# A change to a kernel

A Trainium2 kernel in raw Bass. Each change is traced through the code before it is run; then its result is given, and at the end why.

## The inputs

From the reference program:

~~~python
D_MODEL = 1024
BATCH = 1
SEQ = 256
DEPTH = 2
CHUNK = 64
Q_BLOCK = 128
EPS = 1e-6
ML_HEADS = 4
ML_HD = 256
ML_W = ML_HEADS * ML_HD
ML_CONV = 4
GLA_HEADS = 4
GLA_DK = 64
GLA_DV = 128
GLA_WK = GLA_HEADS * GLA_DK
GLA_W = GLA_HEADS * GLA_DV
GLA_RANK = 16
GLA_TAU = 16.0
DSA_HEADS = 4
DSA_HD = 128
DSA_W = DSA_HEADS * DSA_HD
IDX_HEADS = 8
IDX_DIM = 64
TOPK_MAX = 256
REL_BUCKETS = 32
REL_MAX_DIST = 128
D_MIX = ML_W + GLA_W + DSA_W
COLUMN_LAYOUT = (
    ('ml_q', ML_W), ('ml_k', ML_W), ('ml_v', ML_W), ('ml_o', ML_W), ('ml_z', ML_W),
    ('ml_i', ML_HEADS), ('ml_f', ML_HEADS),
    ('gla_q', GLA_WK), ('gla_k', GLA_WK), ('gla_v', GLA_W), ('gla_a', GLA_RANK), ('gla_r', GLA_W),
    ('dsa_q', DSA_W), ('dsa_k', DSA_W), ('dsa_v', DSA_W), ('dsa_z', DSA_W),
    ('idx_q', IDX_HEADS * IDX_DIM), ('idx_k', IDX_DIM), ('idx_w', IDX_HEADS),
)
N_IN = sum(width for _, width in COLUMN_LAYOUT)
DEPTH_2 = 1
D_FF = 2816
A_HEADS = 8
A_HEAD_DIM = 64
def setup_inputs(seed=0):
    out = dict(first_inputs(seed))
    for name, value in second_inputs(seed + 1).items():
        if name != "x":
            out[name + "_2"] = value
    return out
def setup_inputs(seed=0):
    import zlib
    import numpy as np
    out = dict(_drawn_inputs(seed))
    spreads = {}
    factors = {'ml_conv_b': 6.504,
     'ml_b_i': 64.0,
     'ml_norm_g': 4.247,
     'gla_b_a': 8.0,
     'gla_norm_g': 6.184,
     'dsa_q_g': 8.0,
     'dsa_k_g': 8.0,
     'rel_bias': 3.843,
     'ffn1_norm_2': 3.202,
     'mix_norm_2': 3.166,
     'gmlp_ln_g_2': 8.0,
     'gmlp_ln_b_2': 51.002,
     'gmlp_b_s_2': 4.285,
     'b_gate_2': 8.0,
     'ffn2_norm_2': 3.488}
    for name, (base, spread) in spreads.items():
        noise = np.random.default_rng([zlib.crc32(name.encode()), seed]).standard_normal(out[name].shape)
        drawn = base * np.exp(spread * noise) if base else spread * noise
        out[name] = jnp.asarray(drawn.astype(out[name].dtype))
    for name, factor in factors.items():
        out[name] = (out[name] * factor).astype(out[name].dtype)
    return out
~~~

## The kernel

This version passes the check below. Parts that the changes do not touch are left out, as marked.

~~~python
from contextlib import ExitStack
import numpy as np
import concourse.bass as bass
from concourse import mybir
F32 = mybir.dt.float32
F32R = mybir.dt.float32r
I32 = mybir.dt.int32
ALU = mybir.AluOpType
ACT = mybir.ActivationFunctionType
AX_X = mybir.AxisListType.X
P = 128
D = 1024
T = 256
KT = D // P
LAYERS = 2
EPS = 1e-6
RAW = 5
RING = 5
SLOT = 1024
R_IK, R_IQ, R_DQ, R_DK, R_GQ, R_GK, R_GV, R_DV = 1, 2, 6, 8, 10, 12, 14, 16
R_MQ, R_MV, R_DZ, R_GR, R_MO, R_MZ, R_END = 18, 34, 38, 42, 46, 54, 62
DQ_SLOT = 6
MQ_SLOT = 26
GATED = R_END - R_DZ
IN_SLOTS, OUT_SLOTS = 74, 16
EARLY, M_EARLY = 6, 8
AWAKE = 4
BIAS_AT = 28
LAYER_SLOTS = IN_SLOTS + OUT_SLOTS
# ... lines 30 to 54 left out
    return r + 1 if r < 8 else 12 if r < 10 else 16 if r < 12 else r + 5
def m_results_at(p):
    return [r for r in range(32) if m_slots(r) == p + 1]
# ... lines 58 to 64 stand in the diff
        if p < EARLY + 2:
            return p == 3
        return p >= 54 and p % 3 == 0
    if FFN1_AT <= p < MIX_AT or p >= FFN2_AT:
# ... lines 69 to 74 stand in the diff
C_SEL = C_LEV + (LEVELS - 1) * P
C_CAUS = C_SEL + 4 * P
C_END = C_CAUS + 3 * P
HOT = 384
YS = 4
V_G, V_MG, V_GG, V_DQ, V_DK, V_GAINS = 0, 8, 16, 20, 21, 22
V_CW, V_CB, V_GB, V_BI, V_BF, V_WA = 22, 86, 102, 104, 105, 106
V_END = V_WA + 256
# ... lines 83 to 99 left out
def build(nc, d, out):
    ctx = ExitStack()
    with ctx:
# ... lines 103 to 106 left out
        raw = sb("raw", [P, RAW, SLOT])
        ring = sb("ring", [P, RING, 2, SLOT], F32R)
        const = sb("const", [P, C_END])
        par = sb("par", [P, V_WA])
# ... lines 111 to 119 left out
        rms = sb("rms", [P, 1024])
        iw = sb("iw", [P, 2, 8])
        aT = sb("aT", [P, 2, 4])
        ik = sb("ik", [P, T])
# ... lines 124 to 146 left out
        wa = rden[:, :]
# ... lines 148 to 150 left out
        rows = mq[:, 6, :]
# ... lines 152 to 159 left out
        gate = gat[:, :].rearrange("p (r t) -> p r t", r=6)
        G_I, G_F, G_E, G_CUM, G_M, G_FM = range(6)
        G_LF, G_A = G_F, G_I
        iq = mq[:, 0:4, :]
# ... lines 164 to 181 left out
        ps = [ctx.enter_context(nc.psum_tensor(f"ps{b}", [P, 512], F32)) for b in range(8)]
# ... lines 183 to 190 left out
        bias_rows = nc.dram_tensor("bias_rows", [4, P, HOT], F32)
        ident = const[:, C_ID:C_ID + P]
        ones = const[:, C_ONE:C_ONE + P]
        tri = const[:, C_TRI:C_TRI + P]
        names = """g_in const_in par_in par2_in rb_in bias_ps bias_sb bias_out bias_in pads hi y_hi y_lo x_f x_hi b_hi b_lo rest_in tap
        dve_steps act_steps pool_steps slots_used evac gated
        sq ssq var0 rms0 u_hi u_lo early xs_free sq_sum rms_last last_f x_g ffn_t ffn_u x_lo gatef gateln arow gateT gateT_ev iwT iwT_ev rows dec_d dec_e dec_m emr_in
        gl_ps gl_x gl_abs gl_ln gl_cum lev_d lev_e lev_q lev_k lev_ps lev_ev levx_ev
        gout gout_ev gsq gssq gvar grms idx_ps idx_relu idx_used pen
        dsq dvar drms k_scaled q_fac tokT dqk_in rows_hi rows_lo bias_r pick_in wa_in dl_ps dl dl_max dl_e dl_p dT dT_ev dpv dpv_ev
        conv_out conv_e mqk_in ms mp mnum num_ev den den_sq hsq hssq hvar hrms
        sum_out x_new ffn_e ffn_h a_ps a_max a_e a_p a_T a_T_ev a_pv a_pv_ev
        at_done m_pads wT_in wT_cut ln_in ge_t ge_e ge_done ln_v ln_r vln sg sg_done mo_e merged stored""".split()
        S = {n: sem(n) for n in names}
# ... lines 205 to 210 stand in the diff
        @block.sync
        def _(sp):
            def fetch(g, slot):
                p = g % LAYER_SLOTS
                if g < FFN1_AT and DQ_SLOT <= p < DQ_SLOT + 8:
                    first, q = slot - (p - DQ_SLOT) % 4, (p - DQ_SLOT) % 4
                    src = d["w"][first:first + 4, :, 2 * P * q:2 * P * (q + 1)].rearrange("j p n -> p j n")
                    sp.dma_start(raw[:, g % RAW, :].rearrange("p (j n) -> p j n", j=4), src)\
                        .then_inc(slot_in[g % RAW], 16)
                else:
                    sp.dma_start(raw[:, g % RAW, :], d["w"][slot]).then_inc(slot_in[g % RAW], 16)
            sp.dma_start(par[:, V_G:V_MG], d["par"][0][:, V_G:V_MG]).then_inc(S["g_in"], 16)
            fetch(0, 0)
            sp.dma_start(x[:, 4:KT, :], d["x"][:, 4:KT, :]).then_inc(x_in[1], 16)
            for g in range(1, RAW):
                fetch(g, g)
            sp.dma_start(const[:, C_LEV:], d["const"][:, C_LEV:]).then_inc(S["rest_in"], 16)
            sp.dma_start(par2[:], d["par2"]).then_inc(S["par2_in"], 16)
# ... lines 229 to 235 stand in the diff
                if g < FFN1_AT:
                    p = g % LAYER_SLOTS
                    return g + 4 if 50 <= p < 54 else g - 4 if 54 <= p < 58 else g
# ... lines 239 to 242 left out
            def load_bias(it):
                sp.wait_ge(S["bias_out"], 16)
                sp.wait_ge(S["dvar"], it * 2 + 1)
                for u, (h0, nh, n, first) in enumerate(((0, 4, P, T - 1), (0, 2, T, P - 1), (2, 2, T, P - 1))):
                    src = bass.AP(bias_rows, h0 * P * HOT + first, [[HOT - 1, P], [P * HOT, nh], [1, n]])
                    sp.dma_start(biasm[:, u, :].rearrange("p (h n) -> p h n", h=nh), src)\
                        .then_inc(S["bias_in"], 16)
            for g in range(RAW, TOTAL_SLOTS):
# ... lines 251 to 254 left out
                sp.wait_ge(lo[g % RAW], g // RAW)
                fetch(g, stored_at(g))
            for k in range(0, KT, 2):
                if k < KT - 2:
                    sp.wait_ge(S["x_f"], FINAL_AT + k // 2 + 1)
                    if k == KT - 4:
                        sp.wait_ge(S["last_f"], 1)
                else:
                    sp.wait_ge(S["last_f"], 2)
                sp.dma_start(out[:, k:k + 2, :], xn[:, k:k + 2, :]).then_inc(S["stored"], 16)
            sp.wait_ge(S["stored"], 16 * (KT // 2))
        @block.gpsimd
        def _(pool):
            step = Steps(pool, S["pool_steps"])
            def split(p, reg=0, per=0):
# ... lines 270 to 275 stand in the diff
                                                  ring[:, g % RING, 0, part].bitcast(F32), ALU.subtract)
                        if a == 0:
                            step(last)
                    last.then_inc(lo[g % RAW], 1)
# ... lines 280 to 282 left out
            pool.memset(wa[:], 0.0).then_inc(S["pads"], 1)
# ... lines 284 to 288 left out
            pool.tensor_tensor(rb_r[32:64, :], rb[32:64, :], rb_hi[32:64, :].bitcast(F32), ALU.subtract)\
# ... lines 290 to 294 left out
            for it in range(LAYERS):
# ... lines 296 to 300 left out
                def level_keys(lv):
# ... lines 302 to 305 left out
                    def first(ap):
# ... lines 307 to 314 left out
                def clear_rows():
                    pool.wait_ge(S["slots_used"], it * LAYER_SLOTS + 1)
# ... lines 317 to 344 left out
            pool.tensor_tensor(xn[:, KT - 3, :], xn[:, KT - 3, :], rms[:, 0:T], ALU.mult).then_inc(S["last_f"], 1)
# ... lines 346 to 348 left out
        def _(act):
# ... lines 350 to 357 left out
            def inverse_root(n, v, r, ready, count, done):
                act.wait_ge(ready, count)
                step(act.activation(r, v, ACT.Ln))
                act.activation(r, r, ACT.Exp, scale=-0.5).then_inc(done, 1)
            def root(v, r, ready, count, done):
                act.wait_ge(ready, count)
                act.activation(r, v, ACT.Sqrt).then_inc(done, 1)
            def split(p, reg=0, per=0):
                g = p + RING
# ... lines 367 to 373 stand in the diff
                    act.activation(ps[3][:, :] if b == 0 and not last else sqs[:, b * 512:(b + 1) * 512],
                                   x[:, 2 * b:2 * b + 2, :].rearrange("p a t -> p (a t)"), ACT.Square)\
                        .then_inc(S["sq"], 1)
            def early(n, g, col, ks=range(KT)):
                for k in ks:
# ... lines 379 to 382 left out
                    act.activation(xs[:, k, 0, :], x[:, k, :], ACT.Identity, scale=g[:, col + k:col + k + 1])\
                        .then_inc(S["u_hi"], 1)
            def factor(n):
                inverse_root(n, var_ps, rms[:, 0:T], S["var0"], n + 1, S["rms0"])
            def norm(n, g, col, used):
                for k in range(KT):
# ... lines 389 to 391 left out
                    else:
                        act.wait_ge(S["slots_used"], used)
# ... lines 394 to 400 left out
            split(-RING + 1)
            act.dma_start(par[:, V_MG:], d["par"][0][:, V_MG:V_WA]).then_inc(S["par_in"], 16)
            split(-RING + 2)
            squares(0)
            split(-RING + 3)
            for h in range(4):
                act.wait_ge(S["bias_ps"], h + 1)
                act.activation(relu4[:, h, :], ps[4 + h][:, 0:HOT], ACT.Copy, scale=-1.0).then_inc(S["bias_sb"], 1)
            act.wait_ge(S["bias_sb"], 4)
            act.dma_start(bias_rows.ap().rearrange("h p n -> p h n"), relu4).then_inc(S["bias_out"], 16)
            for p in range(-RING + 4, 0):
                split(p)
            for it in range(LAYERS):
# ... lines 414 to 421 stand in the diff
                    act.sem_inc(S["evac"], 1)
                def evacuate(r):
                    act.wait_ge(S["slots_used"], it * LAYER_SLOTS + slots_until(r))
                    src = ps[r % 4]
                    if r < R_GQ:
                        ins = act.activation(dtok[:, r - R_DQ, :], src[:, :], ACT.Copy)
                    elif r < R_GK:
                        ins = act.activation(gq[:, r - R_GQ, :], src[:, 0:T], ACT.Copy, scale=0.125)
                    elif r < R_GV:
                        ins = act.activation(gk[:, r - R_GK, :], src[:, 0:T], ACT.Copy)
                    elif r < R_DV:
                        ins = act.activation(gv[:, r - R_GV, :], src[:, :], ACT.Copy)
                    elif r < R_MQ:
                        ins = act.activation(dv[:, r - R_DV, :], src[:, :], ACT.Copy)
                    elif r < R_MV:
# ... lines 437 to 439 left out
                        ins = act.activation(ca[:, m % 2, :], src[:, 0:T], ACT.Identity,
                                             scale=par[:, V_CW + 4 * m + 3:V_CW + 4 * m + 4],
                                             bias=par[:, V_CB + m:V_CB + m + 1])
# ... lines 443 to 447 left out
                    else:
                        m = r - R_DZ
                        if R_MO <= r < R_MZ:
                            dst = src[:, T:2 * T]
                        else:
                            dst = ex[:, m % 4, :]
# ... lines 454 to 457 left out
                def gate_softplus():
                    act.wait_ge(S["gatef"], it + 1)
                    step(act.activation(gate[0:4, G_E, :], gate[0:4, G_E, :], ACT.Exp, scale=-1.0))
                    act.activation(gate[0:4, G_E, :], gate[0:4, G_E, :], ACT.Ln, bias=1.0).then_inc(S["gateln"], 1)
                def index_relu(p):
                    for e in range(2):
                        act.wait_ge(S["idx_ps"], it * 8 + 2 * p + e + 1)
                        bank = ps[4 + 2 * (p % 2) + e]
                        act.activation(bank[:, 0:384], bank[:, 0:384], ACT.Relu).then_inc(S["idx_relu"], 1)
# ... lines 467 to 472 left out
                def forget_softplus():
                    act.wait_ge(S["gl_abs"], it + 1)
                    step(act.activation(gs[:, 1, :], gs[:, 1, :], ACT.Exp, scale=-1.0))
                    act.activation(gs[:, 1, :], gs[:, 1, :], ACT.Ln, bias=1.0).then_inc(S["gl_ln"], 1)
                def decay_top(h):
                    act.wait_ge(S["rows"], it * 4 + h + 1)
# ... lines 479 to 482 left out
                def level_exp(lv):
# ... lines 484 to 486 left out
                    n, half = 1 << lv, 1 << (lv - 1)
                    dst = gs[:, 2, :].rearrange("p (m n) -> p m n", n=n)
                    src = gs[:, 1, :].rearrange("p (m n) -> p m n", n=n)
# ... lines 490 to 492 left out
                def across():
                    act.wait_ge(S["lev_ps"], it * (LEVELS + 1) + LEVELS + 1)
                    for e in range(2):
                        act.activation(gax[:, e, :, :].rearrange("p a t -> p (a t)"), ps[6 + e][:, 0:T],
                                       ACT.Copy).then_inc(S["levx_ev"], 1)
# ... lines 498 to 508 left out
                def dsa_across(w, c):
                    act.wait_ge(S["tokT"], it * 4 + 2 * w + c + 1)
                    dst = dqk[:, 4 * w + 2 * c:4 * w + 2 * c + 2, :].rearrange("p a t -> p (a t)")
# ... lines 512 to 537 left out
                def dsa_exp(u):
                    act.wait_ge(S["dl_max"], it * 3 + u + 1)
                    for q in range(4 if u == 0 else 2):
                        n = P if u == 0 else T
                        c = q if u == 0 else 2 + 2 * u + q
                        ins = act.activation(lg[:, u, q * n:(q + 1) * n], lg[:, u, q * n:(q + 1) * n], ACT.Exp, scale=-1.0,
                                             bias=lmin[:, c:c + 1], accum_out=lsum[:, c:c + 1])
# ... lines 545 to 678 left out
            def m_evacuate(r):
                done = MIX_AT + (r + 1 if r < 8 else 12 if r < 10 else 16 if r < 12 else r + 5)
                act.wait_ge(S["slots_used"], done)
                src = ps[r % 4]
# ... lines 683 to 691 left out
                else:
                    c, dst = r - 16, mq if r < 24 else dqk
                    ins = act.activation(dst[:, c % 8, :], src[:, 0:T], ACT.Tanh, scale=0.5,
                                         bias=gains2[:, U_B + c:U_B + c + 1])
                ins.then_inc(S["evac"], 1)
            def softmax_exp(h):
                act.wait_ge(S["a_max"], h + 1)
                for a, b, c in ((0, P, 2 * (h % 2)), (P, 3 * P, 2 * (h % 2) + 1)):
                    ins = act.activation(lg[:, h % 2, a:b], lg[:, h % 2, a:b], ACT.Exp, scale=-1.0,
                                         bias=lmin[:, c:c + 1], accum_out=lsum[:, c:c + 1])
                ins.then_inc(S["a_e"], 1)
            def turned(h):
# ... lines 704 to 706 left out
                act.activation(pml[:, h % 2, :], ps[7][:, 0:384], ACT.Copy).then_inc(S["a_T_ev"], 1)
# ... lines 708 to 714 left out
            def branch_hi(k):
# ... lines 716 to 720 left out
                act.activation(branch(k, 0), branch_in(k), ACT.Copy).then_inc(S["b_hi"], 1)
# ... lines 722 to 739 left out
            for r in range(M_EARLY):
                act.wait_ge(S["early"], LAYERS * EARLY + r + 1)
# ... lines 742 to 751 left out
            def merged(n):
                act.wait_ge(S["merged"], n + 1)
                if n >= YS:
                    act.wait_ge(S["slots_used"], MIX_OUT_AT + n - YS + 1)
                act.activation(ys[:, n % YS, 0, :], mq[:, n, :], ACT.Copy).then_inc(S["y_hi"], 1)
# ... lines 757 to 777 left out
        def _(dve):
            step = Steps(dve, S["dve_steps"])
            tt, ts, stt = dve.tensor_tensor, dve.tensor_scalar, dve.scalar_tensor_tensor
            def flat(ap):
                return ap.rearrange("p a t -> p (a t)")
            def refine(v, r):
                step(tt(v, v, r, ALU.mult))
                step(tt(v, v, r, ALU.mult))
                step(stt(r, v, -3.0, r, ALU.add, ALU.mult))
            def mean_square(dst, src, n, done):
                ts(dst, src, 1.0 / n, EPS, ALU.mult, ALU.add).then_inc(done, 1)
            def split(p, reg=0, per=0):
# ... lines 790 to 795 stand in the diff
                for k in ks:
                    dve.wait_ge(S["u_hi"], n * KT + (k + 1))
                    if first and k % 2 == 0:
                        dve.wait_ge(x_in[k // 4], 16)
                        dve.sem_inc(S["x_new"], 1)
                    stt(xs[:, k, 1, :], x[:, k, :], g[:, col + k:col + k + 1], xs[:, k, 0, :].bitcast(F32),
                        ALU.mult, ALU.subtract).then_inc(S["u_lo"], 1)
# ... lines 803 to 820 left out
            def times_factor(dst, bank, scale):
                n = dst.shape[0]
                return stt(dst, ps[bank][0:n, 0:T], -0.5 * scale, rms[0:n, 0:T], ALU.mult, ALU.mult)\
                    .then_inc(S["early"], 1)
# ... lines 825 to 833 left out
            def norm_lo(n, g, col):
                for k in range(KT):
                    dve.wait_ge(S["x_hi"], n * KT + (k // 2 * 2 + 2))
                    stt(xs[:, k, 1, :], xn_ps(k), g[:, col + k:col + k + 1], xs[:, k, 0, :].bitcast(F32),
                        ALU.mult, ALU.subtract).then_inc(S["x_lo"], 1)
            def split_y(src, at, count):
                dve.wait_ge(S["y_hi"], count)
                tt(ys[:, at, 1, :], src, ys[:, at, 0, :].bitcast(F32), ALU.subtract).then_inc(S["y_lo"], 1)
            def update_x(n, slots, by):
                for b in range(4):
                    if b < 3:
                        dve.wait_ge(S["sum_out"], n * 3 + b + 1)
                    else:
                        dve.wait_ge(S["slots_used"], slots)
                    dst = flat(x[:, 2 * b:2 * b + 2, :])
                    ins = stt(dst, ps[4 + b][:, :], by, dst, ALU.mult, ALU.add)
# ... lines 850 to 852 left out
            dve.wait_ge(S["g_in"], 16)
            step(ts(gains[:, V_G:V_MG], par[:, V_G:V_MG], -0.5, None, ALU.mult))
            early_lo(0, par, V_G, True, range(4))
# ... lines 856 to 861 stand in the diff
            ts(gains2[:, U_B:U_END], par2[:, U_B:U_END], 0.5, None, ALU.mult)
            dve.wait_ge(S["rest_in"], 16)
            for a in (0, 32):
# ... lines 865 to 868 left out
            for it in range(LAYERS):
                def rows_lo():
                    dve.wait_ge(S["rows_hi"], it * 2 + 2)
                    rows2 = gate[0:4, G_M:G_FM + 1, :].rearrange("p r t -> p (r t)")
                    tt(rows_r[32:36, :], rows2, rows_r[0:4, :].bitcast(F32), ALU.subtract).then_inc(S["rows_lo"], 1)
# ... lines 874 to 880 left out
                def gate_abs():
                    evacuated(0)
                    stt(gate[0:4, G_E, :], gate[0:4, G_F, :], -1.0, gate[0:4, G_F, :], ALU.mult, ALU.max).then_inc(S["gatef"], 1)
                def gate_scan():
# ... lines 885 to 888 left out
                    tt(gate[0:4, G_A, :], gate[0:4, G_I, :], gate[0:4, G_CUM, :], ALU.subtract).then_inc(S["arow"], 1)
# ... lines 890 to 893 left out
                    tt(gate[0:4, G_FM, :], gate[0:4, G_CUM, :], gate[0:4, G_M, :], ALU.add).then_inc(S["arow"], 1)
# ... lines 895 to 904 left out
                def index_sum(p):
                    for e in range(2):
                        h = 2 * p + e
                        dve.wait_ge(S["idx_relu"], it * 8 + h + 1)
                        for k, (a, b) in enumerate(((0, P), (P, 3 * P))):
                            src, w = ps[4 + 2 * (p % 2) + e][:, a:b], iw[:, k, h:h + 1]
# ... lines 911 to 919 left out
                def forget_abs():
                    dve.wait_ge(S["gl_x"], it + 1)
                    stt(gs[:, 1, :], gs[:, 0, :], -1.0, gs[:, 0, :], ALU.mult, ALU.max).then_inc(S["gl_abs"], 1)
# ... lines 923 to 963 left out
                def level_distance(lv):
                    n, half = 1 << lv, 1 << (lv - 1)
# ... lines 966 to 972 left out
                def level_queries(lv):
# ... lines 974 to 977 left out
                    def second(ap):
# ... lines 979 to 981 left out
                def level_take(lv):
                    if lv == 0:
                        dve.wait_ge(S["lev_ps"], it * (LEVELS + 1) + 1)
                    n, half = (1 << lv, (1 << lv) // 2) if lv else (P, 0)
# ... lines 986 to 988 left out
                    for e in range(2):
                        src = ps[6 + e][:, :].rearrange("p (a m n) -> p a m n", a=4, n=n)[:, :, :, half:]
                        dst = gat4[:, e, :, :].rearrange("p a (m n) -> p a m n", n=n)[:, :, :, half:]
# ... lines 992 to 1036 left out
                def convolve(m):
                    evacuated(R_MQ + m)
                    w = par[:, V_CW + 4 * m:V_CW + 4 * m + 4]
                    dst = ca[:, m % 2, :]
                    bank = ps[(R_MQ + m) % 4]
# ... lines 1042 to 1053 left out
                def conv_silu(m):
                    dve.wait_ge(S["conv_e"], it * 16 + m + 1)
                    dst = mq[:, m, :] if m < 8 else mk[:, m - 8, :]
                    stt(dst, ps[(R_MQ + m) % 4][:, T:2 * T], 1.0, ca[:, m % 2, :], ALU.add, ALU.mult).then_inc(S["mqk_in"], 1)
# ... lines 1058 to 1062 left out
                def ml_denominator(h):
# ... lines 1064 to 1066 left out
                    stt(e, ps[5][:, 0:T], -1.0, e, ALU.mult, ALU.max).then_inc(S["den"], 1)
# ... lines 1068 to 1110 left out
                        63: [(y_tile, 3)], 64: [(ml_mean, 0)], 65: [(ml_norm, 0)],
                        68: [(ml_mean, 1)], 69: [(ml_norm, 1)]}
                for lv in range(LEVELS):
# ... lines 1114 to 1124 stand in the diff
                    dve.wait_ge(S["bias_sb"], 4)
                factor(it, True)
                for r in range(2):
                    early_result(r)
                for c in range(N_UPDATES):
# ... lines 1130 to 1134 left out
                for p in range(EARLY):
                    split(p, it, LAYER_SLOTS)
# ... lines 1137 to 1161 left out
            def ffn(at, n, h_done, y_done, last):
                def gate(f, slot):
                    dve.wait_ge(S["slots_used"], slot + 1)
                    stt(ex[:, 2 + f % 2, :], ps[2 * (f % 2)][:, 0:T], -0.5, rms[:, 0:T], ALU.mult, ALU.mult)\
                        .then_inc(S["ffn_t"], 1)
                def up(f, slot):
                    dve.wait_ge(S["slots_used"], slot + 1)
# ... lines 1169 to 1230 left out
            def gelu_in(c):
                dve.wait_ge(S["evac"], LAYERS * R_END + (12 if c < 2 else 16))
                src = gv[:, c, :] if c < 2 else flat(y[:, 2 * c - 4:2 * c - 2, :])
# ... lines 1234 to 1237 left out
            def gelu_out(c):
                dve.wait_ge(S["ge_e"], c + 1)
                src = gv[:, c, :] if c < 2 else flat(y[:, 2 * c - 4:2 * c - 2, :])
# ... lines 1241 to 1264 left out
            def spatial(pr):
                dve.wait_ge(S["sg"], pr + 1)
                src = ps[4 + pr][:, 0:T].rearrange("p (c i) -> p c i", c=2)
                b = gat4[:, 0, pr, :].rearrange("p (o i) -> p o i", o=1).broadcast_to((P, 2, P))
                dst = ps[4 + pr][:, T:2 * T]
# ... lines 1270 to 1286 left out
            def early_result(r):
                dve.wait_ge(S["slots_used"], MIX_AT + r + 1)
                if r < 4:
                    if r == 0:
                        dve.wait_ge(S["m_pads"], 4)
                    for e in range(2):
                        rows = slice(64 * e, 64 * e + 64)
                        ins = stt(mq[rows, 2 * r + e, :], ps[r][rows, 0:T], -0.5 * 0.125, rms[rows, 0:T],
                                  ALU.mult, ALU.mult)
                    ins.then_inc(S["early"], 1)
# ... lines 1297 to 1317 left out
            def merge(n):
                dve.wait_ge(S["slots_used"], BRANCH_AT + n + 1)
# ... lines 1320 to 1341 left out
            for k in range(KT - 3):
                ins = stt(xn[:, k, :], x[:, k, :], gains2[:, U_FIN + k:U_FIN + k + 1], rms_ps, ALU.mult, ALU.mult)
# ... lines 1344 to 1346 left out
        def _(pe):
            mm = pe.matmul
            def sum_squares(n):
                if n == 0:
                    pe.wait_ge(S["bias_sb"], 1)
                    pe.wait_ge(S["const_in"], 16)
                pe.wait_ge(S["sq_sum"], n + 1)
                for c in range(2):
# ... lines 1355 to 1369 stand in the diff
                return last
            def around_squares(bank, slot, n):
# ... lines 1372 to 1394 stand in the diff
                              start=start, stop=stop)
                for k in range(KT):
                    ready(k, 0)
                    part(*a, k, 0, 0, start=(k == 0))
                    part(*a, k, 1, 0)
                    part(*b, k, 0, 0, start=(k == 0))
                    part(*b, k, 1, 0)
                for k in range(KT):
                    ready(k, 1)
                    last = part(*a, k, 0, 1, stop=(k == KT - 1))
                last.then_inc(S["slots_used"], 1)
                for k in range(KT):
                    last = part(*b, k, 0, 1, stop=(k == KT - 1))
                last.then_inc(S["slots_used"], 1)
            def value_slot(banks, slot, q, by_tile=False):
# ... lines 1410 to 1418 left out
                last.then_inc(S["slots_used"], 1)
            def sum_slot(slot, at, first, last_one):
# ... lines 1421 to 1428 left out
                ins.then_inc(S["slots_used"], 1)
            def early_ready(n):
                def ready(k, part):
                    if part == 0:
                        pe.wait_ge(S["u_hi"], n * KT + (k + 1))
                    else:
                        pe.wait_ge(S["u_lo"], n * KT + (k + 1))
                return ready
            def norm_ready(n):
                def ready(k, part):
# ... lines 1439 to 1443 left out
            def xs_part(k, part):
                return xs[:, k, part, :]
# ... lines 1446 to 1450 left out
            def keep_awake(count):
                zeros = ke[:, :, :, :].rearrange("p b a t -> p (b a t)")
                pe.wait_ge(S["pads"], 1)
                for _ in range(count):
                    mm(ps[7][:, :], zeros[:, 0:P], zeros[:, 0:512], start=True, stop=True)
            keep_awake(AWAKE)
            for it in range(LAYERS):
                def arrived(j):
                    pe.wait_ge(lo[j % RAW], it * (LAYER_SLOTS // RAW) + (j // RAW + 1))
                def evacuated(r):
                    pe.wait_ge(S["evac"], it * R_END + r + 1)
                def bank_free(r):
                    if r - 4 >= R_DZ:
                        pe.wait_ge(S["gated"], it * GATED + r - 4 - R_DZ + 1)
                    elif R_MQ <= r - 4 < R_MV:
                        pe.wait_ge(S["mqk_in"], it * 16 + r - 4 - R_MQ + 1)
                    elif r - 4 >= EARLY:
                        evacuated(r - 4)
                    elif r >= 4:
                        pe.wait_ge(S["early"], it * EARLY + r - 4 + 1)
                def index_columns():
# ... lines 1472 to 1478 stand in the diff
                    pe.wait_ge(S["arow"], it * 3 + 1)
                    pe.wait_ge(S["idx_used"], it * 4 + 1)
                    for tt in range(2):
                        last = mm(ps[4][:, 384 + 4 * tt:388 + 4 * tt], gate[0:4, G_A, tt * P:(tt + 1) * P],
                                  ident[0:4, 0:4], start=True, stop=True)
                    last.then_inc(S["gateT"], 1)
                def spread_rows(h):
# ... lines 1486 to 1490 left out
                    elif h > 1:
                        pe.wait_ge(S["emr_in"], it * 4 + h - 1)
                        pe.wait_ge(S["dec_d"], it * 4 + h - 1)
                    mm(ps[6 + h % 2][:, :], pick[:, h, :], rows_r, start=True, stop=True).then_inc(S["rows"], 1)
                def index_logits(p):
                    evacuated(R_IQ + 3)
# ... lines 1497 to 1499 left out
                    elif p == 1:
                        pe.wait_ge(S["x_hi"], (it + 1) * KT)
                        pe.wait_ge(S["x_lo"], (it + 1) * KT)
                    else:
# ... lines 1504 to 1518 stand in the diff
                        pe.wait_ge(S["k_scaled"], it + 1)
                    else:
# ... lines 1521 to 1525 left out
                    for e in range(2):
                        for tt in range(2):
                            h = 2 * c + e
                            last = pe.transpose(ps[4][:, (2 * e + tt) * P:(2 * e + tt + 1) * P],
                                                dtok[:, 2 * w + tt, h * P:(h + 1) * P], ident)
                    last.then_inc(S["tokT"], 1)
                def level(lv):
# ... lines 1533 to 1541 left out
                    for tt in range(2) if lv < LEVELS else (0,):
                        for pr in range(2):
                            second = (lambda ap: ap.rearrange("p (m n) -> p m n", n=1 << lv)
# ... lines 1545 to 1547 left out
                            keys = slice(tt * P, (tt + 1) * P)
                            queries = keys if lv < LEVELS else slice(P, T)
                            for e in range(2):
                                rows = slice(64 * e, 64 * e + 64)
# ... lines 1552 to 1659 left out
                for p in range(IN_SLOTS):
                    done = results_at(p)
                    if p in VALUE_SLOTS:
# ... lines 1663 to 1667 left out
                        if r == EARLY:
# ... lines 1669 to 1671 left out
                    else:
# ... lines 1673 to 1675 left out
                            around_squares(2, p, it)
                        elif r > 1:
                            bank_free(r)
                            if r == R_MQ:
                                pe.wait_ge(S["q_fac"], it + 1)
                            arrived(p)
# ... lines 1682 to 1694 stand in the diff
                for i in range(OUT_SLOTS):
                    arrived(IN_SLOTS + i)
                    pe.wait_ge(S["y_lo"], it * OUT_SLOTS + (i + 1))
                    sum_slot(IN_SLOTS + i, i % YS, i == 0, i == OUT_SLOTS - 1)
            def here(n):
                pe.wait_ge(lo[n % RAW], n // RAW + 1)
            def ffn(at, n, h_done, y_done):
                here(at)
                here(at + 1)
                first_two((0, at), (1, at + 1), xs_part, early_ready(n))
# ... lines 1705 to 1707 left out
                tile_product(3, 0, at + 3, xs_part).then_inc(S["slots_used"], 1)
                for f in range(2, FFN_TILES):
# ... lines 1710 to 1715 left out
                    tile_product(2 * (f % 2), 0, slot, xs_part).then_inc(S["slots_used"], 1)
# ... lines 1717 to 1719 left out
                    tile_product(2 * (f % 2) + 1, 0, slot + 1, xs_part).then_inc(S["slots_used"], 1)
# ... lines 1721 to 1786 left out
            for p in range(MIX_IN_SLOTS + GATE_SLOTS):
# ... lines 1788 to 1798 left out
                else:
# ... lines 1800 to 1803 left out
                    elif r > 1:
                        m_bank_free(r)
                        here(slot)
                        tile_product(r % 4, 0, slot, xs_part,
                                     freed=(r == M_EARLY - 1 or r == 31)).then_inc(S["slots_used"], 1)
# ... lines 1809 to 1814 left out
            for n in range(KT):
# ... lines 1816 to 1821 left out
                for g in range(2):
                    last = tile_product(n % 4, g, slot, lambda k, part: branch(4 * g + k, part), range(4), at=4 * g,
                                        ready=(lambda k, part: pe.wait_ge(
# ... lines 1825 to 1839 left out
def bucket(rel):
    half, exact = 16, 8
# ... lines 1842 to 1873 left out
    c, at = {}, 0
# ... lines 1875 to 1877 left out
    rows = np.zeros((D, P), np.float32)
# ... lines 1879 to 1901 left out
    both = in_tiles(np.concatenate([a["w_branch_attn_2"][0], a["w_branch_gmlp_2"][0]], 0))
# ... lines 1903 to 1907 left out
    par = np.zeros((LAYERS + 1, P, V_END), np.float32)
# ... lines 1909 to 1937 left out
~~~

## The check

Each version is built for the chip and then run in the instruction-level simulator with its race detector on. The run must end, and the outputs must be finite and agree with the reference within bounds. A version can fail by a data race, a semaphore race, a deadlock, NaN or inf, wrong values, a read of memory that it has not written, or a refusal by the build. The simulator fills memory that was never written with NaN and refuses most reads of bytes that still belong to an earlier tile. The race detector takes semaphore waits and drains, with what follows from them, as order. Queue order serves between TensorE's matmuls and transposes, except in the row-tile case below; on another engine it does not order a compute instruction's write after an earlier compute instruction's read, whatever the distance. It also counts as data races, when nothing orders them, two engines on one PSUM bank and 32-partition quadrant, reads included; two matmuls from different row tiles of one tiling mode into one bank and quadrant; and two Pool instructions in which different Q7 cores both read or both write the same 16 partitions, the cores being counted from each operand's start partition. A wait on an engine's compute instruction covers its earlier compute instructions. Most reads of SBUF or PSUM bytes last written under another tensor's name are refused, padding included.

## Change 1, to the kernel above

~~~diff
--- before.py
+++ after.py
@@ -58,7 +58,7 @@
 assert slots_until(R_END - 1) == IN_SLOTS and m_slots(31) == MIX_IN_SLOTS + GATE_SLOTS
 def on_vector(p):
     if p < 0:
-        return p in (-RING, -RING + 1)
+        return p in (-RING, -RING + 1, -RING + 2)
     if p < LAYER_SLOTS:
         if p == 8:
             return True
@@ -69,6 +69,16 @@
         f = p - FFN1_AT if p < MIX_AT else p - FFN2_AT
         return f % 2 == 1 and f < FFN_SLOTS - 4
     return p % 3 == 0 and p >= MIX_AT + 5 and p != BRANCH_AT + 6
+ROW_I, ROW_GA, ROW_IW, ROW_F, ROWS = 64, 68, 84, 96, 100
+def shares_ring(p, reg, per):
+    return p in (-RING, 1 - RING) or (per and reg == 0 and p in (LAYER_SLOTS - RING, LAYER_SLOTS - RING + 1))
+def shared_parts(second):
+    if second:
+        return [(lambda t: t[:, :, 0:64], lambda t: t[:, :, 0:64])]
+    halves = lambda t: t.rearrange("p k (j c) -> p k j c", j=2)[:, :, :, 0:4]
+    return [(lambda t: halves(t[:, :, 64:128]), lambda t: halves(t[:, :, 0:64])),
+            (lambda t: t[:, :, ROW_GA:ROW_IW], lambda t: t[:, :, 64:80]),
+            (lambda t: t[:, :, ROW_IW:ROW_F], lambda t: t[:, :, 96:108])]
 LEVELS = 8
 C_ID, C_ONE, C_TRI = 0, P, 2 * P
 C_LEV = 3 * P
@@ -205,6 +215,8 @@
         slot_in = [sem(f"slot_in{s}") for s in range(RAW)]
         lo = [sem(f"lo{s}") for s in range(RAW)]
         x_in = [sem(f"x_in{c}") for c in range(2)]
+        def tiles(slot):
+            return slot.rearrange("p (k c) -> p k c", k=KT)
         def both(r):
             return r.rearrange("p (o t) -> p o t", o=1).broadcast_to((P, 2, T))
         block = ctx.enter_context(nc.Block())
@@ -229,7 +241,7 @@
             def load_forget_weights(it):
                 if it:
                     sp.wait_ge(S["gl_ps"], it)
-                sp.dma_start(wa[64:80, :], d["par"][it][0:16, V_WA:V_END]).then_inc(S["wa_in"], 16)
+                sp.dma_start(wa[ROW_GA:ROW_IW, :], d["par"][it][0:16, V_WA:V_END]).then_inc(S["wa_in"], 16)
             sp.wait_ge(S["pads"], 3)
             load_forget_weights(0)
             def stored_at(g):
@@ -270,6 +282,12 @@
                 g = p + RING
                 if not on_vector(p):
                     pool.wait_ge(S["hi"], reg * per + (g + 1))
+                    if shares_ring(p, reg, per):
+                        for dst, src in shared_parts(g % RAW != 0):
+                            last = pool.tensor_tensor(dst(tiles(ring[:, 0, 1, :])), src(tiles(raw[:, g % RAW, :])),
+                                                      dst(tiles(ring[:, 0, 0, :])).bitcast(F32), ALU.subtract)
+                        last.then_inc(lo[g % RAW], 1)
+                        return
                     for a in range(0, SLOT, SLOT // 2):
                         part = slice(a, a + SLOT // 2)
                         last = pool.tensor_tensor(ring[:, g % RING, 1, part], raw[:, g % RAW, part],
@@ -367,7 +385,12 @@
                 if p >= 0:
                     act.wait_ge(S["slots_used"], reg * per + (p + 1))
                 act.wait_ge(slot_in[g % RAW], reg * (16 * per // RAW) + 16 * (g // RAW + 1))
-                act.activation(ring[:, g % RING, 0, :], raw[:, g % RAW, :], ACT.Copy).then_inc(S["hi"], 1)
+                if shares_ring(p, reg, per):
+                    for dst, src in shared_parts(g % RAW != 0):
+                        ins = act.activation(dst(tiles(ring[:, 0, 0, :])), src(tiles(raw[:, g % RAW, :])), ACT.Copy)
+                else:
+                    ins = act.activation(ring[:, g % RING, 0, :], raw[:, g % RAW, :], ACT.Copy)
+                ins.then_inc(S["hi"], 1)
             def squares(n, last=False):
                 for b in range(4):
                     act.wait_ge(S["x_new"], n * N_UPDATES + (b + 1))
@@ -414,8 +437,8 @@
                 act.wait_ge(S["par_in"], it * 16 + 16)
                 def row_results():
                     act.wait_ge(S["early"], it * EARLY + 1)
-                    act.activation(gate[0:4, G_I, :], rows[0:4, :], ACT.Identity, bias=par[0:4, V_BI:V_BI + 1])
-                    act.activation(gate[0:4, G_F, :], rows[32:36, :], ACT.Identity, bias=par[0:4, V_BF:V_BF + 1])\
+                    act.activation(gate[0:4, G_I, :], rows[ROW_I:ROW_I + 4, :], ACT.Identity, bias=par[0:4, V_BI:V_BI + 1])
+                    act.activation(gate[0:4, G_F, :], rows[ROW_F:ROW_F + 4, :], ACT.Identity, bias=par[0:4, V_BF:V_BF + 1])\
                         .then_inc(S["evac"], 1)
                 def early_result(r):
                     act.wait_ge(S["early"], it * EARLY + r + 1)
@@ -790,6 +813,12 @@
                 g = p + RING
                 if on_vector(p):
                     dve.wait_ge(S["hi"], reg * per + (g + 1))
+                    if shares_ring(p, reg, per):
+                        for dst, src in shared_parts(g % RAW != 0):
+                            ins = tt(dst(tiles(ring[:, 0, 1, :])), src(tiles(raw[:, g % RAW, :])),
+                                     dst(tiles(ring[:, 0, 0, :])).bitcast(F32), ALU.subtract)
+                        ins.then_inc(lo[g % RAW], 1)
+                        return
                     tt(ring[:, g % RING, 1, :], raw[:, g % RAW, :], ring[:, g % RING, 0, :].bitcast(F32),
                        ALU.subtract).then_inc(lo[g % RAW], 1)
             def early_lo(n, g, col, first=False, ks=range(KT)):
@@ -856,6 +885,7 @@
             split(-RING)
             early_lo(0, par, V_G, True, range(4, KT))
             split(-RING + 1)
+            split(-RING + 2)
             add_squares(0)
             dve.wait_ge(S["par2_in"], 16)
             ts(gains2[:, 0:U_GAINS], par2[:, 0:U_GAINS], -0.5, None, ALU.mult)
@@ -1114,11 +1144,12 @@
                     jobs.setdefault(18 + lv, []).insert(0, (level, lv))
                 jobs[18].insert(0, (top, 1))
                 def early_result(r):
-                    dve.wait_ge(S["slots_used"], it * LAYER_SLOTS + (r + 1))
+                    dve.wait_ge(S["slots_used"], it * LAYER_SLOTS + max(r + 1, 2))
                     if r == 0:
-                        times_factor(rows, 0, 1.0)
+                        times_factor(rows[0:ROWS, :], 0, 1.0)
                     elif r < R_IQ:
-                        times_factor(ik[:], r, 1.0)
+                        stt(ik[64:P, :], ps[0][0:64, 0:T], -0.5, rms[0:64, 0:T], ALU.mult, ALU.mult)\
+                            .then_inc(S["early"], 1)
                     else:
                         times_factor(iq[:, r - R_IQ, :], r % 4, 0.125)
                 if it == 0:
@@ -1355,15 +1386,16 @@
                     last = mm(ps[4][:, 0:T], ones, sqs[:, c * T:(c + 1) * T], start=(c == 0), stop=(c == 1))
                 last.then_inc(S["ssq"], 1)
             PARTS = ((0, 0), (0, 1), (1, 0))
-            def tile_product(bank, half, slot, rhs, ks=range(KT), at=0, ready=None, freed=False, first=True, final=True):
+            def tile_product(bank, half, slot, rhs, ks=range(KT), at=0, ready=None, freed=False, first=True, final=True,
+                             m=P):
                 order = [(k, w, x) for k in ks for w, x in PARTS]
                 if ready:
                     order = [(k, w, 0) for k in ks for w in (0, 1)] + [(k, 0, 1) for k in ks]
                 for i, (k, wp, xp) in enumerate(order):
                     if ready and wp == 0:
                         ready(k, xp)
-                    last = mm(ps[bank][:, half * T:(half + 1) * T],
-                              ring[:, slot % RING, wp, (at + k) * P:(at + k + 1) * P], rhs(k, xp),
+                    last = mm(ps[bank][0:m, half * T:(half + 1) * T],
+                              ring[:, slot % RING, wp, (at + k) * P:(at + k) * P + m], rhs(k, xp),
                               start=(first and i == 0), stop=(final and i == len(order) - 1))
                     if freed and (wp, xp) == PARTS[-1] and k < KT - 1:
                         last.then_inc(S["xs_free"], 1)
@@ -1372,23 +1404,20 @@
                 tile_product(bank, 0, slot, xs_part, range(KT // 2), final=False)
                 sum_squares(n)
                 tile_product(bank, 0, slot, xs_part, range(KT // 2, KT), first=False).then_inc(S["slots_used"], 1)
-            def in_turn(slot):
+            def opening():
                 def third(wp, xp):
                     for k in range(KT):
-                        if slot == 0 and wp == 0:
+                        if wp == 0:
                             early_ready(0)(k, xp)
-                        last = mm(ps[slot][:, 0:T], ring[:, slot, wp, k * P:(k + 1) * P], xs_part(k, xp),
-                                  start=(wp == xp and k == 0), stop=((wp, xp) == (slot, 1 - slot) and k == KT - 1))
+                        last = mm(ps[0][0:ROWS, 0:T], ring[:, 0, wp, k * P:k * P + ROWS], xs_part(k, xp),
+                                  start=(wp == xp and k == 0), stop=(xp == 1 and k == KT - 1))
                     return last
-                pe.wait_ge(S["hi"], slot + 1)
+                pe.wait_ge(S["hi"], 2)
                 third(0, 0)
-                if slot:
-                    third(0, 1)
-                pe.wait_ge(lo[slot], 1)
-                last = third(1, 0)
-                if slot == 0:
-                    last = third(0, 1)
-                last.then_inc(S["slots_used"], 1)
+                pe.wait_ge(lo[0], 1)
+                pe.wait_ge(lo[1], 1)
+                third(1, 0)
+                third(0, 1).then_inc(S["slots_used"], 2)
             def first_two(a, b, rhs, ready):
                 def part(bank, slot, k, wp, xp, start=False, stop=False):
                     return mm(ps[bank][:, 0:T], ring[:, slot % RING, wp, k * P:(k + 1) * P], rhs(k, xp),
@@ -1472,7 +1501,7 @@
                     evacuated(0)
                     pe.wait_ge(S["rest_in"], 16)
                     for tt in range(2):
-                        last = mm(ps[4][:, 8 * tt:8 * tt + 8], rows[:, tt * P:(tt + 1) * P], ident[:, 96:104],
+                        last = mm(ps[4][:, 8 * tt:8 * tt + 8], rows[0:ROWS, tt * P:(tt + 1) * P], ident[0:ROWS, ROW_IW:ROW_IW + 8],
                                   start=True, stop=True)
                     last.then_inc(S["iwT"], 1)
                 def gate_columns():
@@ -1504,15 +1533,17 @@
                         pe.wait_ge(S["idx_used"], it * 4 + p - 1)
                     two = ps[4 + 2 * (p % 2)], ps[5 + 2 * (p % 2)]
                     halves = [slice(64 * e, 64 * e + 64) for e in range(2)]
-                    for e, rows in enumerate(halves):
-                        mm(two[e][:, 0:P], iq[rows, p, 0:P], ik[rows, 0:P], start=True, stop=True)
-                    for e, rows in enumerate(halves):
-                        mm(two[e][:, P:3 * P], iq[rows, p, P:T], ik[rows, :],
+                    keys = rows[0:64, :], ik[64:P, :]
+                    for e, half in enumerate(halves):
+                        mm(two[e][:, 0:P], iq[half, p, 0:P], keys[e][:, 0:P], start=True, stop=True)
+                    for e, half in enumerate(halves):
+                        mm(two[e][:, P:3 * P], iq[half, p, P:T], keys[e],
                            start=True, stop=True).then_inc(S["idx_ps"], 1)
                 def forget_gate():
                     pe.wait_ge(S["wa_in"], 16 * it + 16)
                     for c in range(2):
-                        last = mm(ps[5][:, c * T:(c + 1) * T], wa[:, c * P:(c + 1) * P], rows, start=True, stop=True)
+                        last = mm(ps[5][:, c * T:(c + 1) * T], wa[0:ROWS, c * P:(c + 1) * P], rows[0:ROWS, :],
+                                  start=True, stop=True)
                     last.then_inc(S["gl_ps"], 1)
                 def dsa_across(w, c):
                     if w:
@@ -1682,13 +1713,13 @@
                             tile_product(r % 4, 0, p, xs_part, freed=(r == EARLY - 1)).then_inc(S["slots_used"], 1)
                         if r == 1:
                             if it == 0:
-                                in_turn(0)
+                                opening()
                                 bias_product()
-                                in_turn(1)
                             else:
                                 arrived(0)
                                 arrived(1)
-                                first_two((0, 0), (1, 1), xs_part, early_ready(it))
+                                tile_product(0, 0, 0, xs_part, ready=early_ready(it), m=ROWS)\
+                                    .then_inc(S["slots_used"], 2)
                     for job, *which in jobs.get(p, ()):
                         job(*which)
                 pe.wait_ge(S["hvar"], it * 2 + 2)
~~~

### Trace

1. Hunks in order.
 - `on_vector`: p = -3 (g = 2) goes from Pool to VectorE.
 - New `ROW_*` constants, `shares_ring` and `shared_parts`: weight slots 0 and 1 are packed into ring slot 0 (`raw` 0 and 1, `ring[:, 0]`).
 - `tiles`: a [P, 8, 128] view of a slot.
 - Forget weights move to `wa[68:84]`, semaphore `wa_in`.
 - Pool, ACT and DVE `split` get the packed form, with `hi` and `lo`.
 - `row_results` reads `rows` 64:68 and 96:100.
 - DVE gains `split(-RING + 2)`.
 - DVE `early_result` waits for 2 slots. r = 0 writes `rows[0:100]`; r = 1 reads `ps[0][0:64]` into `ik[64:P]`; each increments `early`.
 - `tile_product` gets `m`.
 - `in_turn` becomes `opening`, bank 0 only, `slots_used` +2.
 - `index_columns`, `index_logits` and `forget_gate` use `rows[0:100]`, `rows[0:64]` and `ik[64:P]`.
 - The main loop calls `opening()` or one `tile_product(0, 0, 0, ..., m=ROWS)`, +2.

2. Column packing. `halves` of 64:128 with j=2 gives c=32, so destinations are 64:68 and 96:100, from source 0:4 and 32:36. Then 68:84 comes from 64:80, and 84:96 from 96:108. Slot 1 fills 0:64. The union is 0:100 exactly, which is `ROWS`, and the matmul reads `k * P:k * P + ROWS`. Nothing unwritten is read. Old consumers used `rows[0:4]`, `[32:36]`, `wa[64:80]` and `ident[:, 96:104]`; the new ones, 64, 96, 68:84 and 84:92, match.

3. Operand shapes. The widest packed operand has free dims 8, 2 and 4, three in all, and the Trainium skill's page on DVE scalar operands describes `s3s3d3_tt` as three 3-D patterns. Partitions start at 0 throughout the splits. On Pool each core keeps its own 16 partitions for input and output. For r = 1 the inputs `ps[0][0:64]` and `rms[0:64]` start at partition 0 and the output at 64; only one input is PSUM. ACT starts at 64 and 96. No rule broken.

4. Ring reuse. g = 0 and g = 1 both write `ring[:, 0]`, at disjoint columns. The next writer is p = 0 (g = 5), for which ACT waits `slots_used` >= 1; the count leaps 0 to 2 on the last matmul of `opening`, so every read is finished. For layer 1, p = 85 gives g = 90, ring 0, raw 0; p = 86 gives g = 91, raw 1. ACT waits 86 and 87, and slot 85 was the last user of ring 0, so both are clear. 85 % 3 = 1 and 86 % 3 = 2, so Pool does the low parts. In layer 1, p = 0 waits 91 and gets 92.

5. Can the opening hang? PE needs `hi` >= 2, `u_hi`, `lo[0]`, `lo[1]` and `u_lo` up to 8. DVE runs `split(-RING)`, `early_lo(4..7)`, `split(-RING + 1)`, `split(-RING + 2)` and only then `add_squares(0)`. ACT emits `split(-RING + 2)` before `squares(0)`, so `hi` = 3 does not depend on DVE's later work. ACT reaches its `bias_ps` wait after `split(-RING + 3)`, and `bias_product()` follows `opening()`, which needs nothing from that point. The chain is acyclic. Pool skips p = -3 because `split` tests `on_vector`.

6. Lifetime of `rows[0:64]` as keys. `rows` is `mq[:, 6, :]`, overwritten by `conv_silu(6)`; `iq` is `mq[:, 0:4, :]`, whose tile 3 is overwritten by `conv_silu(3)` earlier on the same engine. Any wait that protects `iq` tile 3 from that write also covers `index_logits(3)`'s reads of `rows`. The placement of those jobs and the body of `clear_rows` are left out. `index_logits` opens with `evacuated(R_IQ + 3)`, which by count lies behind both new key writes.

7. PSUM bank 0, the place whose readers changed. Before, r = 0 was read from bank 0 and r = 1 from bank 1. Now both come from bank 0:
 `times_factor(rows[0:ROWS, :], 0, 1.0)` raises `early` to it*6 + 1, then `stt(ik[64:P, :], ps[0][0:64, 0:T], ...)` raises it to it*6 + 2.
 Who writes bank 0 next? Results r = 2 and 3 use banks 2 and 3. r = 4 uses `r % 4` = 0, through `tile_product(r % 4, 0, p, xs_part, ...)`, writing `ps[0][0:128, 0:256]`.

8. Its guard is `bank_free(4)`. Trip by trip: r - 4 = 0; not >= `R_DZ` (38); not in 18..33; not >= `EARLY` (6); so the last branch runs, `pe.wait_ge(S["early"], it * EARLY + r - 4 + 1)`, giving `early` >= 1 in layer 0 and >= 7 in layer 1. That value is reached when the `rows` write completes. The `ik` instruction raises the count to 2 (or 8), which r = 4 does not await. `bank_free(5)` does await 2, but it comes after r = 4 and now protects bank 1, which nothing read.

9. Does another wait order it? After `bank_free` comes `arrived(4)`, on `lo[4]` >= 1: g = 4, p = -1, a Pool split behind ACT's `hi`, with no link to DVE's `ik` read. In layer 1 the same semaphore counts g = 94, split in the previous layer. r = 2's `around_squares` waits `sq_sum`, raised before DVE's factor. The r = 4 `tile_product` passes no `ready`. The jobs table for slots 2 and 3 is partly left out; the printed `index_columns` waits `evacuated(0)`, which follows `early` 1 only. Nothing printed puts PE behind `early` 2.

10. Consequence. A wait covers the signalling instruction and earlier ones, not the next DVE instruction. So the DVE read of `ps[0]` partitions 0:64 and the TensorE write of the same bytes, bank and quadrants 0 and 1, are unordered. The PSUM page of the Trainium skill calls a TensorE write beside a VectorE read in one bank and quadrant a collision that the hardware does not arbitrate. The overlap is also close in time: once `early` reaches 1, PE can start r = 4 while DVE is just starting the `ik` read.

11. Remaining places. `forget_gate` contracts over `wa[0:100]`; rows outside 68:84 are zeroed by `pool.memset(wa[:], 0.0)`, and `rows[0:100]` is wholly written. The `index_logits` halves write separate banks `two[0]` and `two[1]`, so the row tiles do not meet. No fault here.

12. Forecast. Packing, ring reuse and start order hold. The one fault is the unchanged `bank_free(4)`, whose count now covers only the first of two readers of bank 0. It arises in layer 0 at slot 4 and again in layer 1, so a data race on PSUM bank 0 is expected to be reported first.

Verdict before the run: it fails with a data race (chance of passing: 7 in 100).

### Result

The version failed with a data race.

~~~text
PsumBankConflict: PSUM bank conflict (core 0): PE WRITE(ps0) and the earlier DVE READ(ps0) both use PSUM bank 0, partitions 0-31, and nothing orders them: the earlier instruction is DVE instruction #28 and engine PE is only synchronized with DVE instructions through #27.
Prior Instruction I-4508 : DVE TensorScalarPtr wait:S[slots_used]>=2 out=[dt.float32@ik_set+16384:[[256, 64], [1, 256]]] in=[dt.float32@ps0_set:[[512, 64], [1, 256]], -0.5, dt.float32@rms_set:[[1024, 64], [1, 256]]] op0=AluOpType.mult reverse0=False op1=AluOpType.mult reverse1=False apply_transpose=False is_tensor_scalar_addr=False is_scalar_tensor_tensor=True is_tensor_tensor_scan=False negate_second_output=False  update:S[early]++1
Current Instruction I-6997 :  PE Matmult wait:S[lo4]>=1 out=[dt.float32@ps0_set:[[512, 128], [1, 256]]] in=[dt.float32r@xs_set:[[4096, 128], [1, 256]], dt.float32r@ring_set+8192:[[10240, 128], [1, 128]]] start_tensor_calc=True stop_tensor_calc=False tile_size=(128, 128) tile_position=(0, 0) 
~~~

## Trying a fix

Steps 7 to 10 found it: DVE instruction #28 is the `ik` read of `ps0` partitions 0:64; PE's `lo4` matmul is result 4, synchronized only through #27, the `rows` read. `bank_free(4)` must await `early` 2, also in layer 1.

~~~diff
--- before.py
+++ after.py
@@ -1497,5 +1497,5 @@
                         evacuated(r - 4)
                     elif r >= 4:
-                        pe.wait_ge(S["early"], it * EARLY + r - 4 + 1)
+                        pe.wait_ge(S["early"], it * EARLY + max(r - 4 + 1, 2))
                 def index_columns():
                     evacuated(0)
~~~

Result 4 now waits for 2 in layer 0 and 8 in layer 1, which the `ik` instruction raises when it completes; result 5 keeps its count. That instruction needs only `slots_used` 2 (92 in layer 1) and the factor, both independent of result 4, so no cycle arises. The remaining risk is a hidden fault in the left-out job placement, chiefly the longer life of `rows[0:64]`. Chance of passing: 85 in 100.

The patched version passed the check.

The pass confirms that waiting for `early` 2 (8 in layer 1) orders result 4 behind both bank 0 reads, and that the change's packing and row placement hold in the simulator; the patched version was not run on a chip. It cures the fault and undoes no line of the change. It gives up any overlap of result 4's matmuls with the `ik` read. The forecast's risk rested on left-out job placement.

## Why change 1 failed

The rule comes from the message and from the Trainium skill's PSUM page: two engines may not use one PSUM bank and quadrant unordered. Before the change r = 1 was read from bank 1, so `early` 1 covered bank 0's only early reader.

A chip would be at risk as well: the PSUM page reports that an overlapping TensorE write and VectorE read end with status 1004 and mostly wrong read data. Not run on a chip.

The trace in hindsight. Steps 7 and 8 decided it, and they hold. Step 9 looked for another order and found none in print; the message settles the doubt over left-out jobs for layer 0. The failing version's layer 1 case was not reached, since the check stopped at layer 0.

Step 6 rested partly on left-out job placement and `clear_rows`. Step 5 relied on ACT's early `u_hi` lines, some of them left out. The patched version, which keeps the packing, ring reuse and start order, passed the simulator in both layers. No second fault was named.

To carry over. When a change moves a result's read to another PSUM bank, list every reader of that bank, and check that the next matmul into a quadrant they read is ordered after all of them and not just the first, by the count its own guard awaits or by another wait.
